# A change to a kernel

A Trainium2 kernel in raw Bass. Each change is traced through the code before it is run; then its result is given, and at the end why.

## The inputs

From the reference program:

~~~python
D_MODEL = 1024
BATCH = 1
SEQ = 1024
DEPTH = 1
D_MIX = D_MODEL
SSM_WIDTH = D_MIX // 2
SSM_GROUP = 16
SSM_GROUPS = SSM_WIDTH // SSM_GROUP
SSM_STATE = 64
MLA_HEADS = 4
QK_NOPE = 128
QK_ROPE = 64
QK_DIM = QK_NOPE + QK_ROPE
V_HEAD = 128
MLA_WIDTH = MLA_HEADS * V_HEAD
Q_LORA = 256
KV_LORA = 128
PLE_DIM = 256
ROPE_THETA = 10000.0
Q_BLOCK = 128
LN_EPS = 1e-5
RMS_EPS = 1e-6
DT_MIN = 1e-3
DT_MAX = 1e-1
MAX_POS_OFFSET = 4096
DEEPNORM_ALPHA = (2 * DEPTH) ** 0.25
DEEPNORM_BETA = (8 * DEPTH) ** -0.25
IN_SPLITS = (SSM_WIDTH, SSM_WIDTH, Q_LORA, KV_LORA, QK_ROPE, MLA_WIDTH)
D_IN = sum(IN_SPLITS)
IN_SPLIT_POINTS = tuple(int(v) for v in np.cumsum(IN_SPLITS)[:-1])
GRID_W = 64
HEAD_DIM = 64
N_HEADS_DIL = 8
N_HEADS_NA = 8
WIDTH_DIL = N_HEADS_DIL * HEAD_DIM
WIDTH_NA = N_HEADS_NA * HEAD_DIM
DIL_PATTERNS = ((128, 1), (512, 4), (2048, 16))
QUERY_BLOCK = 64
NA_ROWS_MAX = 8
NA_COLS = 16
T5_BUCKETS = 32
T5_MAX_DISTANCE = 1024
D_FF = 2816
CONV_WIDTH = 3
def setup_inputs(seed=0):
    out = dict(first_inputs(seed))
    for name, value in second_inputs(seed + 1).items():
        if name != "x":
            out[name + "_2"] = value
    return out
def setup_inputs(seed=0):
    import zlib
    import numpy as np
    out = dict(_drawn_inputs(seed))
    spreads = {}
    factors = {'a_re': 64.0,
     'a_im': 64.0,
     'log_dt': 64.0,
     'b_re': 64.0,
     'b_im': 64.0,
     'c_re': 64.0,
     'c_im': 64.0,
     'b_glu': 8.0,
     'q_norm_g': 8.0,
     'kv_norm_g': 8.0,
     'g_mix_2': 8.0,
     'g_ffn_2': 3.758,
     'conv_b_2': 8.0,
     'g_final_2': 2.704}
    for name, (base, spread) in spreads.items():
        noise = np.random.default_rng([zlib.crc32(name.encode()), seed]).standard_normal(out[name].shape)
        drawn = base * np.exp(spread * noise) if base else spread * noise
        out[name] = __import__('jax').numpy.asarray(drawn.astype(out[name].dtype))
    for name, factor in factors.items():
        out[name] = (out[name] * factor).astype(out[name].dtype)
    return out
~~~

## The kernel

This version passes the check below. Parts that the changes do not touch are left out, as marked.

~~~python
import math
from contextlib import ExitStack
import numpy as np
import concourse.bass as bass
from concourse import mybir
F32 = mybir.dt.float32
I32 = mybir.dt.int32
F32R = mybir.dt.float32r
ALU = mybir.AluOpType
ACT = mybir.ActivationFunctionType
P = 128
SEQ = 1024
D = 1024
FT = D // P
BANK = 512
# ... lines 16 to 35 left out
VEC = {}
# ... lines 37 to 48 left out
def program(nc, t, out):
    with ExitStack() as ctx:
        sems = {}
        def S(name):
            name = ONE_COUNT.get(name, (name, 0))[0]
            if name not in sems:
                sems[name] = ctx.enter_context(nc.semaphore(name))
            return sems[name]
# ... lines 57 to 65 left out
        def rounded_pages(name, a, n):
            return [nc.alloc_sbuf_tensor_at(f"{name}_{k}", [P, PAGE], F32R, offset=pages_at + at * PAGE * 4)[:, :]
                    for k, at in enumerate(range(a, a + n) if isinstance(a, int) else a)]
        ps = ctx.enter_context(nc.psum_tensor("ps", [P, 8, BANK], F32))
        def sb(name, cols, dt=F32):
            return ctx.enter_context(nc.sbuf_tensor(f"sb_{name}", [P, cols], dt))
        def page(a, n=1, off=0):
            return cols(a * PAGE + off, (a + n) * PAGE + off)
# ... lines 74 to 83 left out
        ada = sb("ada", 48)
# ... lines 85 to 92 left out
        def V(name, k):
            a, _ = VEC[name]
# ... lines 95 to 161 left out
        TEMPS_4 = (page(38), page(39), page(16))
        TEMPS_5 = (page(39), page(40), page(41))
        HV, HV2, H4 = pages(24, FT), pages(20, FT), pages(16, 4)
        X3, X4 = pages(12, FT), pages(4, FT)
# ... lines 166 to 205 left out
        TG_HIGH = [of_half(rounded(f"tg_high{i}", a, 2)) for i, a in enumerate((26, 22, 12))] + \
            [quarter(rounded("tg_high3", 4, 4).rearrange("p (k t) -> p k t", k=4), 0, 1)]
        TG_LOW = [of_half(rounded(f"tg_low{i}", a, 2)) for i, a in enumerate((20, 24, 14))] + \
# ... lines 209 to 215 left out
        T_HIGH = [of_half(rounded(f"t_high{i}", a, 2)) for i, a in enumerate((28, 32, 12))] + \
            [quarter(rounded("t_high3", 4, 4).rearrange("p (k t) -> p k t", k=4), 0, 1)]
        T_LOW = [of_half(rounded(f"t_low{i}", a, 2)) for i, a in enumerate((30, 40, 14))] + \
# ... lines 219 to 235 left out
        DVE_STEP = {n: i + 1 for i, n in enumerate((
# ... lines 237 to 247 left out
        def steps_of(items, per_turn, turns):
            out_, left = [], list(range(len(turns)))
# ... lines 250 to 301 left out
        def attention_dve(dve, A, bufs, items, per_turn, turns, scale, before):
            SBUF, PTB = bufs
            n, step, used = len(items), 0, 0
            for what in steps_of(items, per_turn, turns):
# ... lines 306 to 308 left out
                if isinstance(what, str):
                    _, dst, times = turns[int(what)]
# ... lines 311 to 402 left out
        def dl_pe(pe):
            for u in range(DL_UNITS + DL_OUT):
                if u < DL_UNITS:
                    hp, b = divmod(u, 8)
                    first = dl_window(b)[0]
                    if u >= 2:
                        pe.wait_ge(S("dil_scores_read"), 2 * (u - 1))
                    for i in range(2):
                        h = slice(64 * i, 64 * i + 64)
                        pe.matmul(ps[:, 2 * (u % 2) + i, 0:256], DQ[h, hp, b * P:(b + 1) * P],
                                  DK[h, hp, first:first + 256], start=True, stop=True)
# ... lines 414 to 517 left out
        def na_unit(u):
            hp, m = divmod(u, 8)
            first = max(m - 1, 0)
            return hp, m, 8 * first, min(m + 2, 8) - first
# ... lines 522 to 617 left out
        def na_pool(pool, then):
            pool.wait_ge(S("colm_landed"), 16)
            for u in range(NA_UNITS):
                hp, m, _, n = na_unit(u)
# ... lines 622 to 637 left out
        NORMS = {"ln_emb": 8, "kv_norm": 1, "q_norm": 2, "ln_1": 8, "rms_mix": 8, "rms_ffn": 8, "final": 8}
        def tiles_to(N, k):
            names = list(NORMS)
            return sum(NORMS[x] for x in names[:names.index(N)]) + k
        def norms_to(N):
            return list(NORMS).index(N) + 1
# ... lines 644 to 653 left out
        def spread_tiles(pe, x, bank=4):
# ... lines 655 to 658 left out
        def norm_pe(pe, N, kts, src, ones_, centered, T, ready=None, parts=FT):
# ... lines 660 to 666 left out
            for k in range(kts):
                pe.wait_ge(S("norm_square"), tiles_to(N, k + 1))
# ... lines 669 to 671 left out
        SUMMED = ("rms_ffn", "final")
        ADDED = {"rms_ffn": 4, "final": 4}
        def added_to(N, k):
            return FT - 2 + (ADDED["rms_ffn"] - 1) * SUMMED.index(N) + max(k, 1)
        def summed_to(N, k):
            return tiles_to("rms_ffn", 0) + (FT - ADDED["rms_ffn"]) * SUMMED.index(N) + k - ADDED[N] + 1
        def square_act(act, N, k, src, T):
            if k - 2 >= ADDED[N]:
                act.wait_ge(S("norm_square_used"), summed_to(N, k - 2))
            elif k >= 2:
                act.wait_ge(S("tile_added"), added_to(N, k - 2))
            act.activation(T[k % 2], src(k), ACT.Square).then_inc(S("norm_square"), 1)
        def square_dve(dve, N, k, T):
            if k == 0:
                return
            dve.wait_ge(S("norm_square"), squares_to(N, k + 1))
            if k >= 2:
                dve.wait_ge(S("tile_added"), added_to(N, k - 1))
            dve.tensor_tensor(T[2], T[0] if k == 1 else T[2], T[k % 2], ALU.add).then_inc(S("tile_added"), 1)
        def sum_pe(pe, N, T):
            pe.wait_ge(S("tile_added"), added_to(N, ADDED[N] - 1))
            sum_tiles(pe, 0, ones[:], T[2], True, False)
            for k in range(ADDED[N], FT):
                pe.wait_ge(S("norm_square"), squares_to(N, k + 1))
# ... lines 696 to 723 stand in the diff
            for j in range(4):
                at = slice(32 * j, 32 * j + 32)
# ... lines 726 to 740 stand in the diff
                .then_inc(S("tile_added"), 1)
        def final_root_act(act, i):
            act.wait_ge(S("norm_square_used"), final_summed(i))
            act.activation(FINAL_STD[i], FINAL_SUM[i], ACT.Sqrt, bias=eps[:, 1:2])\
                .then_inc(S("norm_std"), 1)
        def final_rstd_dve(dve, i):
            dve.wait_ge(S("norm_std"), norms_to("final") + i)
# ... lines 748 to 754 stand in the diff
            act.wait_ge(S("norm_square_used"), summed_to(N, FT - 1))
            act.activation(T[2][:, 256:512], ps[:, 0, 0:256], ACT.Sqrt, bias=eps[:, epscol:epscol + 1])\
                .then_inc(S("norm_std"), 1)
        def squares_act(act, N, kts, src, epscol, centered, T):
            for k in range(kts):
                if centered:
                    act.wait_ge(S("norm_centred"), centred_to(N, k + 1))
                if k >= 2:
                    act.wait_ge(S("norm_square_used"), tiles_to(N, k - 1))
                act.activation(T[k % 2], src(k), ACT.Square).then_inc(S("norm_square"), 1)
            act.wait_ge(S("norm_square_used"), tiles_to(N, kts))
            act.activation(T[2][:, 256:512], ps[:, 2, 0:256], ACT.Sqrt, bias=eps[:, epscol:epscol + 1])\
                .then_inc(S("norm_std"), 1)
        def norm_act(act, N, kts, src, dst, gain, bias, epscol, centered, T):
            squares_act(act, N, kts, src, epscol, centered, T)
            for k in range(kts):
                act.wait_ge(S("norm_scaled"), tiles_to(N, k + 1))
                if bias is None:
                    act.activation(dst(k), dst(k), ACT.Copy, scale=gain(k)).then_inc(S("norm_ready"), 1)
                else:
                    act.activation(dst(k), dst(k), ACT.Identity, scale=gain(k), bias=bias(k))\
                        .then_inc(S("norm_ready"), 1)
# ... lines 777 to 802 left out
        def scaled_to(what):
            return tiles_to("ln_1", 0) + [x for x in MIX_DVE if x[0] in "zm" and x[1:] != "ean"].index(what) + 1
        def y_ready(k, what="y"):
            return tiles_to("ln_1", 0) + [x for x in MIX_ACT if x[0] in "yh"].index((what, k)) + 1
        def squares_to(N, k):
            return tiles_to(N, k) - (FT if N in SUMMED else 0)
# ... lines 809 to 811 left out
        def latent_sums_pe(pe, i):
            pe.wait_ge(S("norm_square"), tiles_to("kv_norm", i + 1))
# ... lines 814 to 818 left out
        def latent_spread_pe(pe, N):
            pe.wait_ge(S("norm_rstd"), norms_to(N))
            if N == "q_norm":
                pe.wait_ge(S("norm_scaled"), tiles_to("kv_norm", 1))
# ... lines 823 to 831 left out
        def latent_square_act(act, i):
            if i:
                act.wait_ge(S("norm_square_used"), tiles_to("kv_norm", i))
            act.activation(TEMPS_2[i], latent(i)[0], ACT.Square).then_inc(S("norm_square"), 1)
        def latent_root_act(act, N, i):
            act.wait_ge(S("norm_square_used"), tiles_to("kv_norm", i + 1))
            at = 256 if N == "q_norm" else 0
            act.activation(LATENT_ROOT[N], ps[:, 7, at:at + 256], ACT.Sqrt, bias=eps[:, 1:2]).then_inc(S("norm_std"), 1)
        def latent_gain_act(act, i):
            x, _, gain = latent(i)
            act.wait_ge(S("norm_scaled"), tiles_to("kv_norm", i + 1))
            act.activation(x, x, ACT.Copy, scale=gain).then_inc(S("norm_ready"), 1)
# ... lines 844 to 859 left out
        def pp_products(pe, halves, ready=None):
            for n, (w_, x_) in enumerate(((W_PP_HIGH, PT_HIGH), (W_PP_LOW, PT_HIGH), (W_PP_HIGH, PT_LOW))):
                for s in halves:
# ... lines 863 to 865 left out
                    for kt in range(2):
                        at = kt * BANK + m % 4 * P
                        mm = pe.matmul(ps[:, PP_BANK[s], :], w_[:, m // 4, at:at + P],
                                       x_[:, kt, nt * BANK:(nt + 1) * BANK], start=n == 0 and kt == 0,
# ... lines 870 to 872 left out
        def embed_pe(pe):
# ... lines 874 to 896 left out
            for k in range(FT):
                if k == 3:
                    pp_products(pe, (10,))
                pe.wait_ge(S("norm_square"), k + 1)
# ... lines 901 to 922 left out
        def embed_act(act):
# ... lines 924 to 941 left out
            for k in range(FT):
# ... lines 943 to 945 left out
                act.activation(TEMPS_1[k % 2], XN[:, k, :], ACT.Square).then_inc(S("norm_square"), 1)
# ... lines 947 to 951 left out
            for k in range(FT):
                act.wait_ge(S("norm_scaled"), k + 1)
                act.activation(XH[k], XN[:, k, :], ACT.Identity, bias=V("ln_emb_b", k)).then_inc(S("norm_ready"), 1)
# ... lines 955 to 1011 left out
        FIRST, N_GATES = 2, 8
        class Blocks:
            def __init__(self, base, first, order, tile0, sum0, dve, dve0, act, act0):
                self.base, self.first, self.order = base, first, order
                self.at = {x: i for i, x in enumerate(self.order)}
                self.tiles, self.sums, self.paired = tile0 + 2 * first, sum0, base == B_WOUT2
                self.dve = {x: dve0 + i + 1 for i, x in enumerate(dve)}
                self.act = {x: act0 + i + 1 for i, x in enumerate(act)}
            def done(self, n, p):
                return self.tiles + self.at[n, p] + 1
            def summed(self, n, s):
                if self.paired:
                    return self.sums + 4 * (n // 2) + n % 2 + {3: 1, 2: 3}[s]
                return self.sums + 2 * (n - self.first) + {3: 1, 2: 2}[s]
# ... lines 1026 to 1072 left out
        OUT_PART = {x: H_MERGED + i + 1 for i, x in enumerate(OUT_PARTS)}
# ... lines 1074 to 1079 left out
        def parts_before(X):
            return nth(X.base + 2 * X.first - 1) + 1
# ... lines 1082 to 1095 left out
        DOWN_STEPS = [(1, 0), (1, 1), (2, 0), (2, 1)] + [(p, j) for j in range(2, DOWN_PAIRS) for p in (2, 1)] + \
            [(p, j) for j in range(DOWN_PAIRS) for p in (5, 6)] + [(p, j) for j in range(DOWN_PAIRS - 1) for p in (3, 7)] + \
            [(7, DOWN_PAIRS - 1), (3, DOWN_PAIRS - 1)] + [(4, j) for j in range(DOWN_PAIRS)]
        DOWN_AT = {x: i for i, x in enumerate(DOWN_STEPS)}
        N_STEPS = len(DOWN_STEPS)
# ... lines 1101 to 1112 left out
        DOWN_DVE = {x: len(gates_dve) + len(out_dve) + len(up_dve) + i + 1 for i, x in enumerate(down_dve)}
# ... lines 1114 to 1132 left out
        def down_weights(p, j):
            d = down_load(p, j)
            return half_of(down_second(d) if p == 4 else down_first(d), p in (2, 5, 3, 4))
        def down_input(p, j):
            return half_of(act_at(2 * j + (p in (2, 3, 4))), p in (7, 3))
# ... lines 1138 to 1140 left out
        def _(sp):
# ... lines 1142 to 1167 left out
            for b in [4, 5, 6, 7] + [x for j in range(8, 28, 2) for x in (j + 1, j)] + list(range(28, B_UKV)):
# ... lines 1169 to 1187 left out
            def stage(b0, per, its, srcs):
                for j, (src, cols) in enumerate(srcs(0)):
# ... lines 1190 to 1192 left out
                if its > 1:
                    kinds = KINDS[b0 - B_WOUT:b0 - B_WOUT + per]
                    more = {"w_split": kinds.count("split"), "raw_used": kinds.count("raw")}
                    with sp.Fori(1, its) as i:
                        for j, (src, cols) in enumerate(srcs(i)):
# ... lines 1198 to 1226 left out
            for hp in range(4):
                if hp >= 2:
                    sp.wait_ge(S("na_scores_read"), 16 * (hp - 1))
                for i in range(2):
                    for r in range(16):
                        first = min(max(r - 4, 0), 8)
                        src = bass.AP(t["rpb"].tensor, (15 * (2 * hp + i) + r - first) * P + 48, [[1, 8], [P, 8], [1, 24]])
                        sp.dma_start(NB[8 * r:8 * r + 8, hp % 2, i, 0, 8 - first:16 - first, :], src)\
# ... lines 1235 to 1277 left out
                    sp.wait_ge(S("spilled"), 32 + 16 * (n - 4))
                    sp.dma_start(act_spill[n - 4], ACTV[:, (n - 4) % 6, :]).then_inc(S("spilled"), 16)
            for d in range(4 * DOWN_PAIRS):
                turn, j = divmod(d, DOWN_PAIRS)
                upper = t["w_down"][(j + 8) % DOWN_PAIRS]
                lower = t["w_down"][DOWN_PAIRS + (j + 8) % DOWN_PAIRS]
                a, b, landed = down_first(d), down_second(d), S(f"w_landed{down_slot(d)}")
                if d < RING:
                    name, count = slot_free(B_DOWN + d)
                    sp.wait_ge(S(name), count)
                else:
                    sp.wait_ge(*down_freed(d - RING))
                if turn == 0:
                    sp.dma_start(a, upper).then_inc(landed, 16)
                elif turn == 1:
                    sp.dma_start(half_of(a, 0), half_of(upper, 0)).then_inc(landed, 16)
                    sp.dma_start(b, lower).then_inc(landed, 16)
                elif turn == 2:
                    sp.dma_start(a, upper).then_inc(landed, 16)
# ... lines 1297 to 1308 stand in the diff
        def _(pool):
            def ada_sum(a):
                b = ADA_BLOCKS[a]
                x = ring[:, b % RING, :]
                pool.wait_ge(S(f"w_landed{b % RING}"), 16 * (b // RING + 1))
                rows = x.rearrange("p (k n) -> p k n", k=FT)
                pool.tensor_tensor(rows, rows, csilu[:].unsqueeze(2).to_broadcast((P, FT, P)), ALU.mult)\
                    .then_inc(S("ada_step"), 1)
                for s, w in enumerate((512, 256)):
                    pool.wait_ge(S("ada_step"), 3 * a + s + 1)
                    pool.tensor_tensor(x[:, 0:w], x[:, 0:w], x[:, w:2 * w], ALU.add).then_inc(S("ada_step"), 1)
                pool.wait_ge(S("ada_step"), 3 * a + 3)
                pool.tensor_tensor(x[:, 0:P], x[:, 0:P], x[:, P:2 * P], ALU.add).then_inc(S("ada_summed"), 1)
            def in_low(i):
                pool.wait_ge(S("win_high"), i + 1)
                pool.tensor_tensor(IN_LOW[i], ring[:, IN_BLOCK[i] % RING, :], IN_HIGH[i].bitcast(F32), ALU.subtract)\
                    .then_inc(S("win_split"), 1)
            for i in range(3):
                pool.wait_ge(S("act_step"), ACT_STEP[f"w_pp_high{i}"])
# ... lines 1328 to 1483 left out
            def split_sums(X, free):
                split0 = parts_before(X)
                for s, (n, p) in enumerate(X.order):
# ... lines 1487 to 1512 left out
            for s in range(POOL_STEPS):
                high = W_DOWN[s % 4]
                pool.wait_ge(S("w_high"), down_high_done(s))
                pool.tensor_tensor(half_of(high, 1), down_weights(*DOWN_STEPS[s]), half_of(high, 0).bitcast(F32), ALU.subtract)\
                    .then_inc(S("w_split"), 1)
        @block.scalar
        def _(act):
# ... lines 1520 to 1684 left out
            def biased(k):
                act.wait_ge(S("norm_scaled"), scaled_to(("z", k)))
                act.activation(HV[:, k, :], X2[:, k, :], ACT.Identity, bias=V("ln_b", k)).then_inc(S("norm_ready"), 1)
# ... lines 1688 to 1700 left out
            def mixed_high(k):
                act.wait_ge(S("norm_scaled"), scaled_to(("m", k)))
                act.activation(HH[k], X2[:, k, :], ACT.Identity, scale=gains[:, k:k + 1], bias=ada[:, k:k + 1])\
                    .then_inc(S("norm_ready"), 1)
                if k >= 4:
                    act.wait_ge(S("h_split"), k - 3)
                act.activation(H4[:, k % 4, :], X2[:, k, :], ACT.Identity, scale=gains[:, k:k + 1], bias=ada[:, k:k + 1])\
# ... lines 1708 to 1799 left out
            for s in range(1, n_parts + 1):
                n, p = GATES.order[s - 1]
                first, last = n == FIRST, n == N_GATES - 1
                if p == 1:
                    partial(GATES, n, 1, P1_G, None if first else GATES.dve["c11", n - 1])
                    if first:
# ... lines 1806 to 1808 left out
                elif p == 6:
                    partial(GATES, n, 6, U2_G, None if first else GATES.dve["c12", n - 1])
                elif p == 7:
                    partial(GATES, n, 7, U3_G, None if first else GATES.dve["c22", n - 1])
# ... lines 1813 to 1864 left out
            for k in range(FT):
                act.wait_ge(S("norm_scaled"), tiles_to("rms_ffn", k + 1))
                act.activation(HH[k], HV2[:, k, :], ACT.Identity, scale=gains[:, 8 + k:9 + k], bias=ada[:, 24 + k:25 + k])\
                    .then_inc(S("h_high"), 1)
            for k in range(FT):
                act.activation(HV2[:, k, :], HV2[:, k, :], ACT.Identity, scale=gains[:, 8 + k:9 + k],
                               bias=ada[:, 24 + k:25 + k]).then_inc(S("norm_ready"), 1)
            def down_high(s):
# ... lines 1873 to 1875 left out
                else:
                    act.wait_ge(S("down_used"), s - 3)
# ... lines 1878 to 1881 left out
                act.activation(half_of(W_DOWN[s % 4], 0), down_weights(p, j), ACT.Copy).then_inc(S("w_high"), 1)
# ... lines 1883 to 1888 left out
                act.activation(half_of(A_DOWN[s % 4], 0), down_input(p, j), ACT.Copy).then_inc(S("ffn_high"), 1)
# ... lines 1890 to 1971 left out
            act.activation(stat[:, 0:1], eps[:, 1:2], ACT.Sqrt)
            for s in range(4, N_STEPS):
                p, j = DOWN_STEPS[s]
                down_high(s)
                if p == 2 and 3 <= j < 7:
                    if j == 5:
                        act.wait_ge(S("block_dve"), UP.dve["right_v", N_UP - 1])
                    bring_back(j + 1)
                elif (p, j) == (1, 7):
                    act.dma_start(X4[:, 0:4, :], x_spill[:, 0:4, :]).then_inc(S("back"), 16)
                elif (p, j) == (5, 0):
                    act.dma_start(X4[:, 4:8, :], x_spill[:, 4:8, :]).then_inc(S("landed3"), 16)
                elif p == 6 and 2 <= j < 6:
                    final_square_act(act, j - 2)
                elif (p, j) == (4, 2):
                    for q in range(4, 8):
                        final_square_act(act, q)
                elif p == 4 and 3 <= j < 5:
                    for q in range(2):
# ... lines 1991 to 1999 stand in the diff
            def link(ins):
                chain[0] += 1
                ins.then_inc(S("dve_chain"), 1)
                dve.wait_ge(S("dve_chain"), chain[0])
            def tt(o, a, b, op):
                link(dve.tensor_tensor(o, a, b, op))
            def reduce_angle(a, n):
                link(dve.tensor_scalar(n, a, 1.0 / _TWO_PI, ROUND, ALU.mult, ALU.add))
                link(dve.tensor_scalar(n, n, ROUND, None, ALU.subtract))
                for part in (TP1, TP2, TP3):
                    link(dve.scalar_tensor_tensor(a, n, -part, a, ALU.mult, ALU.add))
                link(dve.tensor_scalar(a, a, PI_IN, -PI_IN, ALU.min, ALU.max))
            def cmul(ore, oim, are, aim, bre, bim, t1):
                tt(ore, are, bre, ALU.mult)
                tt(t1, aim, bim, ALU.mult)
                tt(ore, ore, t1, ALU.subtract)
                tt(oim, are, bim, ALU.mult)
                tt(t1, aim, bre, ALU.mult)
                tt(oim, oim, t1, ALU.add)
# ... lines 2019 to 2073 left out
            for k in range(FT):
                dve.wait_ge(S("norm_ready"), tiles_to("ln_emb", k + 1))
# ... lines 2076 to 2255 left out
            for weights, x in ((SUM_G2, small[:, 272:280]), (SUM_GB, small[:, 280:288])):
                link(dve.tensor_copy(weights, x.unsqueeze(2).to_broadcast((P, FT, 32))))
            dve.wait_ge(S("pp_back"), 16)
            for i in range(2):
                for j in range(4):
# ... lines 2261 to 2266 left out
                    if 0 < m < FT - 1:
                        if m > 1:
                            dve.wait_ge(S("tile_added"), m - 1)
                        dve.tensor_tensor(X2_SUM, X2_SUM if m > 1 else X2[:, 0, :], X2[:, m, :], ALU.add)\
                            .then_inc(S("tile_added"), 1)
            def modulation_1():
                dve.wait_ge(S("ada_read"), 3)
                tt(ada[:, 0:32], ada_raw[:, 0:32], VV("b_ada")[:, 0:32], ALU.add)
                link(dve.scalar_tensor_tensor(gains[:, 0:8], ada[:, 8:16], 1.0, VV("g_mix"), ALU.add, ALU.mult))
# ... lines 2276 to 2289 left out
            def mean_square():
                dve.wait_ge(S("norm_square_used"), tiles_to("rms_mix", FT))
# ... lines 2292 to 2306 left out
            def mixed_norm(k):
                dve.wait_ge(S("norm_stat_read"), 4)
                dve.wait_ge(S("norm_ready"), y_ready(k))
# ... lines 2310 to 2343 left out
            tt(ada[:, 32:48], ada_raw[:, 32:48], VV("b_ada")[:, 32:48], ALU.add)
            link(dve.scalar_tensor_tensor(gains[:, 8:16], ada[:, 32:40], 1.0, VV("g_ffn"), ALU.add, ALU.mult))
# ... lines 2346 to 2360 left out
            def gate_t(i, x, terms):
                for j, (op, y) in enumerate(terms):
# ... lines 2363 to 2412 left out
            def out_sum(n, p, what, tile, t):
                dve.wait_ge(S("tile_done"), OUT.done(n, p))
                first = {"b": "p1", "u3": "c22", "c12": "u2"}
                if what in first:
                    dve.wait_ge(S("block_dve"), OUT.dve[first[what], n])
                m, bank = 2 * n + tile, up_bank(n) + {1: 0, 6: 0, 7: 0, 4: 0, 2: 1, 5: 2, 3: 2}[p]
                x = X3[:, m, t * BANK:(t + 1) * BANK]
                dve.scalar_tensor_tensor(x, ps[:, bank, :], ada[:, 16 + m:17 + m], x, ALU.mult, ALU.add)\
# ... lines 2421 to 2496 left out
            low(H_FFN, lambda k: HV2[:, k, :], lambda k: dve.wait_ge(S("norm_ready"), tiles_to("rms_ffn", k + 1)))
# ... lines 2498 to 2518 left out
            def down_weight_low(s):
                high = W_DOWN[s % 4]
                dve.wait_ge(S("w_high"), down_high_done(s))
                dve.tensor_tensor(half_of(high, 1), down_weights(*DOWN_STEPS[s]), half_of(high, 0).bitcast(F32), ALU.subtract)\
                    .then_inc(S("block_sum"), 1)
            def down_low(s):
# ... lines 2525 to 2528 left out
                dve.tensor_tensor(half_of(high, 1), down_input(*DOWN_STEPS[s]), half_of(high, 0).bitcast(F32), ALU.subtract)\
                    .then_inc(S("ffn_split"), 1)
            def down_pair(j):
                (b11, b12), (b21, b22) = ([half_of(act_at(2 * j + i), h) for h in range(2)] for i in range(2))
# ... lines 2533 to 2537 left out
            def down_t1_t3(j):
                b11, b12, _, b22 = down_pair(j)
# ... lines 2540 to 2542 left out
            def down_t2(j):
                t1, _, _, b22 = down_pair(j)
                dve.wait_ge(S("ffn_split"), DOWN_AT[5, j] + 1)
                down_sum("t2", j, t1, b22, t1, ALU.subtract)
            def down_t4(j):
                t2, _, b21, _ = down_pair(j)
                down_sum("t4", j, b21, b21, t2, ALU.subtract, "t2")
            def down_s1_s2(j):
                d = down_load(5, j)
                a11, s1 = half_of(down_first(d), 0), half_of(down_first(d), 1)
                a21, a22 = half_of(down_second(d), 0), half_of(down_second(d), 1)
# ... lines 2554 to 2556 left out
            def down_s3_s2(j):
                d = down_load(7, j)
                a11, a21, a22 = half_of(down_first(d), 0), half_of(down_second(d), 0), half_of(down_second(d), 1)
# ... lines 2560 to 2562 left out
            def down_s4(j):
                d = down_load(7, j)
                a12, s2 = half_of(down_first(d), 1), half_of(down_second(d), 1)
                down_sum("s4", j, a12, a12, s2, ALU.subtract, "s2_later")
            def down_out(used, bank, row, h, given):
                for m in range(4):
                    x = half_of(X4[:, 4 * row + m, :], h)
                    if m == 0 or used == N_STEPS - 3:
                        dve.wait_ge(S("down_used"), used + m)
                    if given:
                        dve.wait_ge(S("x4_ready"), given + m)
                    dve.scalar_tensor_tensor(x, ps[:, bank + m, :], ada[:, 40 + 4 * row + m:41 + 4 * row + m], x,
                                             ALU.mult, ALU.add).then_inc(S("x4_ready"), 1)
# ... lines 2576 to 2622 left out
            for j in range(DOWN_PAIRS):
                if j == 1:
                    dve.wait_ge(S("back"), 48)
                    down_out(DOWN_AT[2, DOWN_PAIRS - 1] + 1, 4, 0, 0, 0)
                down_low(DOWN_AT[5, j])
                if j == 1:
                    down_out(DOWN_AT[1, DOWN_PAIRS - 1] + 1, 0, 0, 0, 1)
# ... lines 2630 to 2638 left out
            for j in range(DOWN_PAIRS):
                if j == 1:
                    dve.wait_ge(S("landed3"), BACK_FROM[3] + 48)
                    down_out(DOWN_AT[5, DOWN_PAIRS - 1] + 1, 4, 1, 1, 0)
                first, second = sorted(DOWN_AT[p, j] for p in (3, 7))
                down_low(first)
                if j == 1:
                    down_out(DOWN_AT[6, DOWN_PAIRS - 1] + 1, 0, 0, 1, 0)
                if j + 1 < DOWN_PAIRS:
                    down_s3_s2(j + 1)
                    down_s4(j + 1)
                else:
                    down_t4(0)
                down_low(second)
            for j in range(DOWN_PAIRS):
                if j == 2:
                    down_out(DOWN_AT[7, DOWN_PAIRS - 1] + 1, 0, 1, 1, 9)
                elif j == 3:
                    down_out(DOWN_AT[3, DOWN_PAIRS - 1] + 1, 4, 0, 1, 13)
                elif j == 4:
                    for q in range(5, 8):
                        final_add_dve(dve, q)
                elif j == 5:
                    for q in range(8, 12):
                        final_add_dve(dve, q)
                elif j == 8:
                    final_rstd_dve(dve, 0)
# ... lines 2666 to 2677 stand in the diff
                pe.wait_ge(S(f"w_landed{b % RING}"), 16 * (b // RING + 1) if q is None else q * 16 + 16)
            def tile(bank, slot, rhs, kts=FT, at=0, start=True, stop=True, k0=0, step=P, give_back=False, ready=None,
                     between=None):
                for k in range(kts):
                    if ready:
                        ready(k)
                    if between and k == kts // 2:
                        between()
                    for nt in range(2):
                        mm = pe.matmul(ps[:, bank + nt, :], ring[:, slot, at + k * step:at + k * step + P],
                                       rhs(k0 + k)[:, nt * BANK:(nt + 1) * BANK],
                                       start=start and k == 0, stop=stop and k == kts - 1)
                        if give_back and k == 0 and nt == 0:
                            mm.then_inc(S("w_used"), 1)
                return mm
            def ada_column(a, back):
                pe.wait_ge(S("ada_summed"), a + 1)
                a0, n = [x for x in ADA_STAGES if x[0] <= a][-1]
                if a == a0 and a > 0:
# ... lines 2697 to 2705 left out
            def products(bank, w_high, w_low, high, low, give_back=None, ready=None, between=None, step=None, columns={}):
                for k in range(FT):
# ... lines 2708 to 2713 left out
                    for n, (w_, x_) in enumerate(((w_high, high), (w_high, low), (w_low, high))):
                        for nt in range(2):
                            mm = pe.matmul(ps[:, bank + nt, :], w_[:, k * P:(k + 1) * P],
                                           x_[k][:, nt * BANK:(nt + 1) * BANK],
# ... lines 2718 to 2726 left out
            def in_products(bank, parts, x_, start=False, stop=False, ready=None, between=None):
                for k in range(FT):
# ... lines 2729 to 2732 left out
                    for n, w_ in enumerate(parts):
                        for nt in range(2):
                            mm = pe.matmul(ps[:, bank + nt, :], w_[:, k * P:(k + 1) * P],
                                           x_[k][:, nt * BANK:(nt + 1) * BANK], start=start and k == 0 and n == 0,
                                           stop=stop and k == FT - 1 and n == len(parts) - 1)
                return mm
            def in_first():
                for i in range(IN_FIRST):
# ... lines 2741 to 2749 left out
                    if i == 0:
                        in_products(0, (IN_HIGH[0], IN_LOW[0]), XH, start=True, ready=lambda k:
                                    pe.wait_ge(S("norm_ready"), tiles_to("ln_emb", k + 1))).then_inc(S("win_low_used"), 1)
# ... lines 2753 to 2842 left out
            pe.wait_ge(S("norm_ready"), tiles_to("kv_norm", 1))
# ... lines 2844 to 2854 left out
            for m in range(4):
                if m == 0:
                    pe.wait_ge(S("norm_scaled"), tiles_to("q_norm", 2))
# ... lines 2858 to 2865 left out
            pe.wait_ge(S("norm_ready"), tiles_to("q_norm", 2))
# ... lines 2867 to 2909 left out
            def split_with_ada(base, a0, done, free, before, high, low, first, ready, columns):
                for m in range(first, 8):
# ... lines 2912 to 2924 left out
            for m in range(2):
                pe.wait_ge(S("w_split"), nth(B_WPG + 2 * m) + 1)
                pe.wait_ge(S("u_ready"), 7 + m)
                for k in range(FT):
                    if m == 0:
                        pe.wait_ge(*T("u_high", k + 1))
                    for i, w_ in enumerate(w_parts_1(B_WPG + 2 * m)):
                        for nt in range(2):
                            pe.matmul(ps[:, 2 * m + nt, :], w_[:, k * P:(k + 1) * P], UH[k][:, nt * BANK:(nt + 1) * BANK],
# ... lines 2934 to 2949 left out
            pe.wait_ge(S("tile_added"), FT - 2)
# ... lines 2951 to 2957 left out
            for k in range(FT):
                pe.wait_ge(S("norm_square"), tiles_to("ln_1", k + 1))
# ... lines 2960 to 2977 left out
            def values_turned(A, s):
                if A == "na":
                    src, bank = lambda j: VTR[:, j, s * P:(s + 1) * P], 5 + s % 2
                else:
# ... lines 2982 to 2984 left out
                    else:
                        first = P * (s - 7) - 64 if s < 15 else (0, 1, 6, 7)[s - 15] * P
                        src = lambda j: DVT[:, j, first:first + P]
# ... lines 2988 to 3010 left out
            def values(A, base):
                def products_of(b, k, j, parts):
                    n, at = nth(base + b), k * BANK + j * P
                    for w_, x_ in parts:
                        for nt in range(2):
                            mm = pe.matmul(ps[:, 2 * j + nt, :], WR[n % 2 + w_][:, at:at + P],
                                           x_[2 * b + k][:, nt * BANK:(nt + 1) * BANK],
                                           start=b == 0 and k == 0 and w_ == 0 and x_ is HH,
                                           stop=b == 3 and k == 1 and w_ == 2)
                            if b > 0 and k == 0 and j == 0 and w_ == 0 and x_ is HH and nt == 0:
                                mm.then_inc(S("w_used"), 1)
                    return mm
                for b in range(4):
                    pe.wait_ge(S("w_split"), nth(base + b) + 1)
                    if A == "dil" and b == 0:
                        for k in range(2):
                            pe.wait_ge(S("norm_ready"), y_ready(k, "h"))
# ... lines 3028 to 3062 left out
            def block_products(X, inputs, free):
                for s, (n, p) in enumerate(X.order):
# ... lines 3065 to 3081 left out
                    for k in range(4):
                        high, low = block_input(X, p, k)
                        for q, (at, x) in enumerate(((0, high), (0, low), (BANK, high))):
# ... lines 3085 to 3102 left out
            for m in range(8):
# ... lines 3104 to 3110 left out
                for k in range(FT):
                    if m == 0:
                        pe.wait_ge(S("h_split"), H_BRANCH + k + 1)
                    for q, (w_, x_) in enumerate(((0, BH), (0, BL), (2, BH))):
                        for nt in range(2):
                            mm = pe.matmul(ps[:, bank + k // 4 * 2 + nt, :], WR[n % 2 + w_][:, k * P:(k + 1) * P],
                                           x_[k][:, nt * BANK:(nt + 1) * BANK],
# ... lines 3118 to 3133 left out
            for s, (n, p) in enumerate(OUT.order):
# ... lines 3135 to 3143 left out
                for k in range(4):
# ... lines 3145 to 3149 left out
                    for q, (at, x) in enumerate(((0, high), (0, low), (BANK, high))):
# ... lines 3151 to 3156 left out
            def up_first():
                for m in range(2):
                    pe.wait_ge(S("w_split"), nth(B_UP + m) + 1)
                    for k in range(FT):
                        pe.wait_ge(S("h_high"), H_FFN + k + 1)
                        for i, w_ in enumerate(w_parts_up(m)):
                            for nt in range(2):
                                mm = pe.matmul(ps[:, 2 * m + nt, :], w_[:, k * P:(k + 1) * P],
                                               HH[k][:, nt * BANK:(nt + 1) * BANK], start=k == 0 and i == 0, stop=False)
                    mm.then_inc(S("up_low_used"), 1)
                for k in range(FT):
                    pe.wait_ge(S("h_split"), H_FFN + k + 1)
                    for m in range(2):
                        for nt in range(2):
                            mm = pe.matmul(ps[:, 2 * m + nt, :], w_parts_up(m)[0][:, k * P:(k + 1) * P],
                                           HL[k][:, nt * BANK:(nt + 1) * BANK], start=False, stop=k == FT - 1)
                            if k == FT - 1 and m and nt == 0:
                                mm.then_inc(S("w_used"), 1)
                        if k == FT - 1:
                            mm.then_inc(S("tile_done"), 1)
                pe.wait_ge(S("norm_scaled"), tiles_to("rms_ffn", FT))
            up_first()
            for half in range(2):
                n = nth(B_UP + 2 + half)
                pe.wait_ge(S("w_split"), n + 1)
# ... lines 3182 to 3193 stand in the diff
            def down_ready(s):
                pe.wait_ge(*down_split(s))
                pe.wait_ge(S("ffn_split"), s + 1)
            free = {5: 0, 6: 4, 3: 8, 7: 12, 4: 16}
            for s in range(N_STEPS - 4):
                p, j = DOWN_STEPS[s]
                down_ready(s)
                if s in (0, 2):
                    last = N_UP - 2 + s // 2
                    pe.wait_ge(S("block_act"), UP.act["c21", last])
                    pe.wait_ge(S("block_dve"), UP.dve["c12", last])
                for m in range(4):
                    if p in free and j == 0:
                        pe.wait_ge(S("x4_ready"), free[p] + m + 1)
                    mm = down(s, m)
                mm.then_inc(S("down_used"), 1)
# ... lines 3210 to 3223 stand in the diff
    from concourse import mybir as _mybir
    from concourse.bass_utils import run_bass_kernel_spmd as _run
    g = {k: _np.asarray(v) for k, v in inputs.items()}
    def tiled(w, m=P):
        K, M = w.shape
        return _np.ascontiguousarray(w.reshape(K // P, P, M // m, m).transpose(2, 1, 0, 3)
                                     .reshape(M // m, P, K // P * m))
    def cols(v):
        return v.reshape(-1, P).T
    def halves(w):
        K, M = w.shape
        return w.reshape(K, M // 64, 2, 32)[:, :, ::-1].reshape(K, M)
    w_in = g["w_in"][0]
    xs, gs, cq, ckv, kr, gm = _np.split(w_in, _np.cumsum([512, 512, 256, 128, 64]).tolist(), axis=1)
    uq = g["w_uq"][0].reshape(256, MLA_HEADS, 192)
    uq_plain, uq_rot = uq[:, :, :P].reshape(256, 512), uq[:, :, P:].reshape(256, 256)
    ukv = g["w_ukv"][0].reshape(P, MLA_HEADS, 256)
    ukv = _np.concatenate([ukv[:, :, :P].reshape(P, 512), ukv[:, :, P:].reshape(P, 512)], axis=1)
    def pairs(a):
# ... lines 3243 to 3310 left out
~~~

## The check

Each version is built for the chip and then run in the instruction-level simulator with its race detector on. The run must end, and the outputs must be finite and agree with the reference within bounds. A version can fail by a data race, a semaphore race, a deadlock, NaN or inf, wrong values, a read of memory that it has not written, or a refusal by the build. The simulator fills memory that was never written with NaN and refuses most reads of bytes that still belong to an earlier tile. The race detector takes semaphore waits and drains, with what follows from them, as order. Queue order serves between TensorE's matmuls and transposes, except in the row-tile case below; on another engine it does not order a compute instruction's write after an earlier compute instruction's read, whatever the distance. It also counts as data races, when nothing orders them, two engines on one PSUM bank and 32-partition quadrant, reads included; two matmuls from different row tiles of one tiling mode into one bank and quadrant; and two Pool instructions in which different Q7 cores both read or both write the same 16 partitions, the cores being counted from each operand's start partition. A wait on an engine's compute instruction covers its earlier compute instructions. Most reads of SBUF or PSUM bytes last written under another tensor's name are refused, padding included.

## Change 1, to the kernel above

~~~diff
--- before.py
+++ after.py
@@ -696,28 +696,34 @@
                 sum_tiles(pe, 0, ones[:], T[k % 2], False, k == FT - 1).then_inc(S("norm_square_used"), 1)
             pe.wait_ge(S("norm_rstd"), norms_to(N))
             spread_tiles(pe, T[2][:, 256:512]).then_inc(S("norm_spread"), 1)
-        FINAL_HALVES = (1, 0)
-        FINAL_SUM, FINAL_STD = [ps[:, 4 * (1 - i), 2 * P:3 * P] for i in range(2)], [page(17)[:, i * P:(i + 1) * P] for i in range(2)]
-        FINAL_SPREAD = [ps[:, 4 * (1 - i):4 * (1 - i) + 4, 0:P] for i in range(2)]
+        FINAL_PARTS = ((BANK, BANK), (0, BANK // 2), (BANK // 2, BANK // 2))
+        FINAL_STD = [page(17)[:, i * P:i * P + n // 4] for i, (_, n) in enumerate(FINAL_PARTS)]
+        FINAL_SUM = [ps[:, 4, 2 * P:3 * P], ps[:, 5, 2 * P:2 * P + 64], ps[:, 0, 2 * P:2 * P + 64]]
+        FINAL_SPREAD = [ps[:, 4:8, 0:P], ps[:, 4:8, 3 * P:3 * P + 64], ps[:, 0:4, 0:64]]
         FINAL_SQUARES = [page(38 + m // 2)[:, m % 2 * BANK:m % 2 * BANK + BANK] for m in range(4)]
-        FINAL_TILES = [(k, 0) for k in range(4)] + [(k, 1) for k in (4, 5, 6, 7, 0, 1, 2, 3)] + [(k, 0) for k in range(4, 8)]
-        FINAL_GIVEN = [5, 6, 7, 8, 17, 18, 19, 20, 21, 22, 23, 24, 25, 26, 27, 28]
+        FINAL_TILES = [(k, 0, BANK) for k in range(4)] + [(k, BANK, BANK) for k in (4, 5, 6, 7, 0, 1, 2, 3)] + \
+            [(k, a, BANK // 2) for a in (0, BANK // 2) for k in range(4, 8)]
+        FINAL_GIVEN = [5, 6, 7, 8] + list(range(17, 33))
         FINAL_ADDED = FT - 2 + ADDED["rms_ffn"] - 1
+        def final_square(q):
+            _, a, n = FINAL_TILES[q]
+            return FINAL_SQUARES[q % 4][:, a % BANK:a % BANK + n]
         def half_of(x, h):
             return x[:, h * BANK:(h + 1) * BANK]
         def final_summed(i):
             return tiles_to("rms_ffn", 0) + FT - ADDED["rms_ffn"] + 1 + i
         def final_sum_pe(pe, i):
-            h = FINAL_HALVES[i]
+            a, n = FINAL_PARTS[i]
+            g = n // 4
             pe.wait_ge(S("tile_added"), FINAL_ADDED + 10)
-            pe.wait_ge(S("x4_ready"), 25 if i else 24)
-            terms = [half_of(TEMPS_4[2], h)] + (FINAL_SQUARES if i else [])
+            pe.wait_ge(S("x4_ready"), (24, 24, 29)[i])
+            terms = [TEMPS_4[2][:, a:a + n]] + ([final_square(8 + 4 * i + q) for q in range(4)] if i else [])
             for q, x in enumerate(terms):
                 if q:
-                    pe.wait_ge(S("norm_square"), squares_to("final", 0) + 12 + q)
+                    pe.wait_ge(S("norm_square"), squares_to("final", 0) + 8 + 4 * i + q)
                 for j in range(4):
                     mm = pe.matmul(FINAL_SUM[i][32 * j:32 * j + 32, :], ones[:, 0:32],
-                                   x[:, P * j:P * j + P], start=q == 0, stop=q == len(terms) - 1)
+                                   x[:, g * j:g * j + g], start=q == 0, stop=q == len(terms) - 1)
             mm.then_inc(S("norm_square_used"), 1)
         def final_spread_pe(pe, i):
             pe.wait_ge(S("norm_rstd"), norms_to("final") + i)
@@ -726,15 +732,15 @@
                 mm = pe.matmul(FINAL_SPREAD[i][:, j, :], pick[at, :], FINAL_STD[i][at, :], start=True, stop=True)
             mm.then_inc(S("norm_spread"), 1)
         def final_square_act(act, q):
-            k, h = FINAL_TILES[q]
+            k, a, n = FINAL_TILES[q]
             act.wait_ge(S("x4_ready"), FINAL_GIVEN[q])
             if q >= 4:
-                act.wait_ge(S("tile_added"), FINAL_ADDED + (3 if q < 8 else (4, 4, 5, 6)[q - 8] if q < 12 else q - 5))
-            act.activation(FINAL_SQUARES[q % 4], half_of(X4[:, k, :], h), ACT.Square).then_inc(S("norm_square"), 1)
+                act.wait_ge(S("tile_added"), FINAL_ADDED + (3 if q < 8 else (4, 4, 5, 6)[q - 8] if q < 12 else 10))
+            act.activation(final_square(q), X4[:, k, a:a + n], ACT.Square).then_inc(S("norm_square"), 1)
         def final_add_dve(dve, q):
-            h, first = FINAL_TILES[q][1], q in (1, 5)
+            a, first = FINAL_TILES[q][1], q in (1, 5)
             dve.wait_ge(S("norm_square"), squares_to("final", 0) + q + 1)
-            y = half_of(TEMPS_4[2], h)
+            y = TEMPS_4[2][:, a:a + BANK]
             if not first:
                 dve.wait_ge(S("tile_added"), FINAL_ADDED + (q - 1 if q < 4 else q - 2))
             dve.tensor_tensor(y, FINAL_SQUARES[0] if first else y, FINAL_SQUARES[q % 4], ALU.add)\
@@ -748,7 +754,8 @@
             dve.reciprocal(FINAL_STD[i], FINAL_STD[i]).then_inc(S("norm_rstd"), 1)
         def final_scale_dve(dve, i, k):
             dve.wait_ge(S("norm_spread"), norms_to("final") + i)
-            x = half_of(X4[:, k, :], FINAL_HALVES[i]).rearrange("p (j t) -> p j t", j=4)
+            a, n = FINAL_PARTS[i]
+            x = X4[:, k, a:a + n].rearrange("p (j t) -> p j t", j=4)
             dve.scalar_tensor_tensor(x, x, V("g_final", k), FINAL_SPREAD[i], ALU.mult, ALU.mult)\
                 .then_inc(S("norm_ready"), 1)
         def root_act(act, N, T, epscol):
@@ -1297,12 +1304,12 @@
                     sp.dma_start(b, lower).then_inc(landed, 16)
                 else:
                     sp.dma_start(half_of(b, 1), half_of(lower, 1)).then_inc(landed, 16)
-            for i, h in enumerate(FINAL_HALVES):
+            for i, (a, n) in enumerate(FINAL_PARTS):
                 for k in range(FT):
                     sp.wait_ge(S("norm_ready"), tiles_to("final", 8 * i + k + 1))
-                    sp.dma_start(out[k * P:(k + 1) * P, h * BANK:(h + 1) * BANK], half_of(X4[:, k, :], h))\
+                    sp.dma_start(out[k * P:(k + 1) * P, a:a + n], X4[:, k, a:a + n])\
                         .then_inc(S("out_written"), 16)
-            sp.wait_ge(S("out_written"), 16 * 2 * FT)
+            sp.wait_ge(S("out_written"), 16 * len(FINAL_PARTS) * FT)
         def ada_given(a):
             return a + 1 if a < 16 else a - 15
         @block.gpsimd
@@ -1991,9 +1998,10 @@
                         final_square_act(act, 2 * j + 2 + q)
                 elif (p, j) == (4, 6):
                     final_root_act(act, 0)
-            for q in range(12, 16):
-                final_square_act(act, q)
-            final_root_act(act, 1)
+            for i in (1, 2):
+                for q in range(4):
+                    final_square_act(act, 8 + 4 * i + q)
+                final_root_act(act, i)
         @block.vector
         def _(dve):
             chain = [0]
@@ -2666,12 +2674,27 @@
                 down_low(DOWN_AT[4, j])
                 if j + 1 < DOWN_PAIRS:
                     down_t4(j + 1)
+            def down_last(i, m):
+                a, n = FINAL_PARTS[i]
+                dve.wait_ge(S("down_used"), N_STEPS - 4 + 4 * (i - 1) + m + 1)
+                x = X4[:, 4 + m, a:a + n]
+                dve.scalar_tensor_tensor(x, ps[:, m, a:a + n], ada[:, 44 + m:45 + m], x,
+                                         ALU.mult, ALU.add).then_inc(S("x4_ready"), 1)
+            for k in range(4):
+                final_scale_dve(dve, 0, k)
+            for m in range(4):
+                down_last(1, m)
+                final_scale_dve(dve, 0, 4 + m)
+            final_rstd_dve(dve, 1)
+            for m in range(3):
+                down_last(2, m)
             for k in range(FT):
-                final_scale_dve(dve, 0, k)
-            down_out(N_STEPS - 3, 0, 1, 0, 0)
-            final_rstd_dve(dve, 1)
+                if k == 6:
+                    down_last(2, 3)
+                final_scale_dve(dve, 1, k)
+            final_rstd_dve(dve, 2)
             for k in range(FT):
-                final_scale_dve(dve, 1, k)
+                final_scale_dve(dve, 2, k)
         @block.tensor
         def _(pe):
             def block_landed(b, q=None):
@@ -3182,12 +3205,13 @@
                 products(4 + 2 * half, *w_parts_up(2 + half), HH, HL, "w_used").then_inc(S("tile_done"), 1)
             block_products(UP, {5: H_UP + 1, 6: H_UP + 2, 7: H_UP + 3, 4: H_UP + 4},
                            ("block_dve", (UP.dve["right_g", 0], UP.dve["right_g", 1])))
-            def down(s, m):
+            def down(s, m, a=0, n=BANK):
                 p = DOWN_STEPS[s][0]
                 weights, x = W_DOWN[s % 4], A_DOWN[s % 4]
                 for q, (w_, x_) in enumerate(((0, 0), (0, 1), (1, 0))):
-                    mm = pe.matmul(ps[:, (4 if p in (2, 5, 3) else 0) + m, :],
-                                   weights[:, w_ * BANK + m * P:w_ * BANK + (m + 1) * P], half_of(x, x_),
+                    mm = pe.matmul(ps[:, (4 if p in (2, 5, 3) else 0) + m, a:a + n],
+                                   weights[:, w_ * BANK + m * P:w_ * BANK + (m + 1) * P],
+                                   x[:, x_ * BANK + a:x_ * BANK + a + n],
                                    start=DOWN_STEPS[s] in ((1, 0), (2, 0), (5, 0)) and q == 0, stop=q == 2,
                                    skip_group_check=True)
                 return mm
@@ -3210,14 +3234,19 @@
                 if (p, j) == (4, 4):
                     final_sum_pe(pe, 0)
             final_spread_pe(pe, 0)
-            for m in range(4):
-                for s in range(N_STEPS - 4, N_STEPS):
-                    if m == 0:
-                        down_ready(s)
-                    mm = down(s, m)
-                mm.then_inc(S("down_used"), 1)
-            final_sum_pe(pe, 1)
-            final_spread_pe(pe, 1)
+            for i in (1, 2):
+                for m in range(4):
+                    for s in range(N_STEPS - 4, N_STEPS):
+                        if i == 1 and m == 0:
+                            down_ready(s)
+                        mm = down(s, m, *FINAL_PARTS[i])
+                    mm.then_inc(S("down_used"), 1)
+                    if (i, m) == (2, 1):
+                        final_sum_pe(pe, 1)
+                    elif (i, m) == (2, 2):
+                        final_spread_pe(pe, 1)
+            final_sum_pe(pe, 2)
+            final_spread_pe(pe, 2)
 def kernel(**inputs):
     import numpy as _np
     import concourse.bacc as _bacc
~~~

### Trace

1. The diff, hunk by hunk.
- Constants: two halves become three parts, (512,512), (0,256), (256,256). `FINAL_SUM` goes to banks 4, 5, 0; `FINAL_SPREAD` to banks 4-7 cols 0:128, banks 4-7 cols 384:448, banks 0-3 cols 0:64. `FINAL_STD` takes page 17 cols 0:128, 128:192, 256:320. `FINAL_TILES` has 20 entries.
- `final_sum_pe`: waits on `x4_ready` 24, 24, 29, and on `norm_square` for four squares per late part.
- `final_square_act`, `final_add_dve`, `final_scale_dve`: column ranges come from the parts.
- SP: 24 stores instead of 16.
- ACT tail: two rounds of four squares and a root.
- DVE tail: `down_last(i, m)` replaces `down_out`, interleaved with scaling.
- PE: `down` takes a column range; the last four steps run over cols 0:256 of banks 0-3, then over cols 256:512, with sum 1 and spread 1 inserted.

2. Counts of `x4_ready`. `down_out` is called for passes 2, 1, 5, 6, 7, 3, four increments each, so it stands at 24 before the tail. `down_last(1, m)` makes 25 to 28 and `down_last(2, m)` makes 29 to 32. `FINAL_GIVEN` is 5-8, then 17-32: q=4..7 get 17-20, q=8..11 get 21-24, q=12..15 get 25-28, q=16..19 get 29-32. That is 20 values for 20 tiles. Consistent.

3. Counts of `tile_added`. Adds run for q=1,2,3 and q=5..11, three plus seven, hence the 10 in `FINAL_ADDED + 10`. Squares q=12..19 wait for 10, so the four buffers have been read by every add before reuse. Squares 12..15 write cols 0:256 of the buffers and 16..19 write cols 256:512, so they do not overlap. For q<12, `a % BANK` is 0 and n is 512, as before. In `final_sum_pe`, `8 + 4 * i + q` with q from 1 to 4 gives 13..16 for i=1 and 17..20 for i=2, one past each square's index. The rhs list uses `final_square(8 + 4 * i + q)` with q from 0: 12..15 and 16..19. These match.

4. Does the tail deadlock? PE runs spread 0, then (1,0)..(1,3), (2,0), (2,1), then sum 1. Sum 1 needs squares 12..15, which need `x4_ready` 28, which needs `down_last(1,3)`, whose wait is `down_used` N_STEPS-4+3+1 = N_STEPS, given after (1,3). The DVE's scaling before that needs only spread 0. After (2,2) PE does spread 1, which waits for `final_rstd_dve(dve, 1)`; that needs ACT's root 1, which needs sum 1. DVE then does `down_last(2,0..2)`, needing `down_used` up to N_STEPS+3, incremented before spread 1. `down_last(2,3)` needs (2,3), which follows spread 1 on PE. Sum 2 needs `x4_ready` 29 and squares up to 19, which need 32, given at k=6 of the scaling. No cycle.

5. Accumulation. The last four steps have j from DOWN_PAIRS-4 of pass 4, not in the start list, so `start` is False and the columns add onto bits set by earlier full-bank writes. `start=True` in sum 1 clears bits of bank 5 and spread 1 clears those of banks 4-7; nothing accumulates there afterwards except sum 1 itself, complete by then. Sum 2 clears bank 0 after its down products are done. Values hold so far.

6. PSUM bank ownership of banks 0-3. PE writes bank m over cols 0:256:
`mm = down(s, m, *FINAL_PARTS[i])` with `mm.then_inc(S("down_used"), 1)`.
DVE reads it with
`dve.scalar_tensor_tensor(x, ps[:, m, a:a + n], ada[:, 44 + m:45 + m], x, ...)` after `dve.wait_ge(S("down_used"), N_STEPS - 4 + 4 * (i - 1) + m + 1)`.
For (1,0) the wait is N_STEPS-3, so the read of bank 0, cols 0:256, follows PE's (1,0).
The question is whether PE's (2,0), writing bank 0, cols 256:512, waits for that read. Between (1,0) and (2,0) PE runs (1,1), (1,2), (1,3), with no wait, because `down_ready(s)` runs only under `if i == 1 and m == 0`. At (2,0) the same condition is false, so no wait is issued either. Even the waits in `down_ready` are on weight and activation splits, taken before (1,0) finished.
Thus PE's write to bank 0 and the DVE's read of bank 0 have no order. The columns are disjoint, but the Trainium skill's PSUM page says that TensorE and VectorE collide by bank and 32-partition quadrant, at different addresses too, and both accesses cover all four quadrants. The check counts this as a data race.

7. Could some other path order it? The first later PE wait is `pe.wait_ge(S("tile_added"), FINAL_ADDED + 10)` and `x4_ready` 24 in `final_sum_pe(pe, 1)`, which come after (2,1). They are after the write in question, and neither value implies 25. DVE also has `final_scale_dve(dve, 0, 0..3)` before `down_last(1,0)`, which makes the read later, near PE's second sweep. The pairs (2,1) against `down_last(1,1)` are open in the same way; (2,2) and (2,3) follow sum 1's wait for squares 12..15, hence for `x4_ready` 28, so they are closed.

8. Banks 4-7. Sum 1's first term writes bank 5 cols 256:320 after only `x4_ready` 24. DVE's `final_scale_dve(dve, 0, k)` reads `FINAL_SPREAD[0]`, banks 4-7, at that time: the scalings of k=0..3 come after 24 is reached and nothing on PE waits for them first. A second unordered pair in bank 5. The last scaling, k=7, comes after increment 28, so even the later terms of sum 1 and ACT's root read of bank 5 are not ordered with it.
Spread 1 is safe: `final_rstd_dve(dve, 1)` follows the scaling on DVE.

9. Banks 0-3 at the end. Sum 2 in bank 0 waits for 29, so `down_last(2,0)` has read it. Spread 2 waits for rstd 2, which is after all scaling of part 1 and after `down_last(2,3)`. These close.

10. Operands and stores. Column slices of 64 and 256 stay within a bank, output quadrants start at 32j, and `FINAL_STD` needs cols up to 320 of page 17. Stores wait on `norm_ready` 8i+k+1, and the final count is 16·3·8 over 24 stores. No refusal is visible.

11. Weighing. The counts, accumulation and wait graph hold. The PE sweep over cols 256:512 re-enters banks 0 and 1 with no wait for the DVE's reads of cols 0:256, and this lack of order holds on every schedule; bank 5 repeats the fault shortly after. The forecast is a data race by PSUM bank conflict between TensorE and VectorE, bank 0 the first candidate.

Verdict before the run: it fails with a data race (chance of passing: 3 in 100).

### Result

The version failed with a data race.

~~~text
PsumBankConflict: PSUM bank conflict (core 0): PE WRITE(ps) and the earlier DVE READ(ps) both use PSUM bank 0, partitions 0-31, and nothing orders them: the earlier instruction is DVE instruction #1689 and engine PE is only synchronized with DVE instructions through #1684.
Prior Instruction I-9014 : DVE TensorScalarPtr wait:S[down_used]>=74 out=[dt.float32@front_set+8192:[[12288, 128], [1, 256]]] in=[dt.float32@ps_set:[[4096, 128], [1, 256]], dt.float32@sb_ada_set+44:[[48, 128], [1, 1]], dt.float32@front_set+8192:[[12288, 128], [1, 256]]] op0=AluOpType.mult reverse0=False op1=AluOpType.add reverse1=False apply_transpose=False is_tensor_scalar_addr=False is_scalar_tensor_tensor=True is_tensor_tensor_scan=False negate_second_output=False  update:S[x4_ready]++1
Current Instruction I-20294 :  PE Matmult out=[dt.float32@ps_set+256:[[4096, 128], [1, 256]]] in=[dt.float32r@ffn_parts_1_139_set+256:[[1024, 128], [1, 256]], dt.float32r@w_parts_2_75_set:[[1024, 128], [1, 128]]] start_tensor_calc=False stop_tensor_calc=False tile_size=(128, 128) tile_position=(0, 0) 
~~~

## Trying a fix

Step 6 found it: DVE #1689, bank 0 columns 0:256, `down_used` 74, is `down_last(1, 0)`; the PE Matmult at `ps_set+256` opens `(2, 0)`. Before each `(2, m)`, PE needs `x4_ready` `25 + m`. Step 8's bank 5 pair needs `norm_ready` through the eighth part-0 scaling.

~~~diff
--- before.py
+++ after.py
@@ -718,4 +718,6 @@
             pe.wait_ge(S("tile_added"), FINAL_ADDED + 10)
             pe.wait_ge(S("x4_ready"), (24, 24, 29)[i])
+            if i == 1:
+                pe.wait_ge(S("norm_ready"), tiles_to("final", FT))
             terms = [TEMPS_4[2][:, a:a + n]] + ([final_square(8 + 4 * i + q) for q in range(4)] if i else [])
             for q, x in enumerate(terms):
@@ -3237,4 +3239,6 @@
             for i in (1, 2):
                 for m in range(4):
+                    if i == 2:
+                        pe.wait_ge(S("x4_ready"), 25 + m)
                     for s in range(N_STEPS - 4, N_STEPS):
                         if i == 1 and m == 0:
~~~

Each second sweep now follows the DVE read of its own bank, and sum 1 follows every part-0 scaling that reads bank 5. Both waits need only `(1, 0)` to `(1, 3)` and spread 0, which PE issues earlier, so no cycle appears. SP already waits for the same `norm_ready` count. The remaining risk is a hidden ordering fault in the later parts or in left-out lines; the printed counts favour a pass. Chance of passing: 88 in 100.

The patched version passed the check.

The pass confirms that the two waits suffice together; neither was tested alone, and the patched version was not run on a chip. It cures the fault: the second sweep of a bank can no longer overlap the DVE's first read of that bank, while work on different banks may still overlap. The new waits before `(2, 2)` and `(2, 3)` add no order, since sum 1, issued before `(2, 2)`, already implied `x4_ready` 28.

## Why change 1 failed

The check and the Trainium skill's PSUM page go by bank and 32-partition quadrant, so disjoint columns protect nothing. Before the change the last four steps swept each of banks 0-3 once, and sum 1 entered bank 0 only at `x4_ready` 25; bank 5 took no late sum. On a chip, that page says, overlapping accesses raise an error and mostly corrupt the read. Whether these overlap in time is not shown.

The trace in hindsight. The forecast was right, and step 6 decided it: the same instruction pair, bank and missing wait as in the message. Step 7 rightly limits the open pairs to `(2, 0)` and `(2, 1)`.

Step 8's second fault, in bank 5, was not reported; the one message printed is of bank 0. The patched version orders that pair too, but no run showed it by itself. Its pass bears out steps 2 to 5 on counts, accumulation and the wait graph in the simulator.

Step 5 takes the last four steps to belong to pass 4. The printed lists give `N_STEPS` as seven times `DOWN_PAIRS`, and the wait of 74 is `N_STEPS - 3`, so there are 77 steps and 11 pairs, and the last four have j from 7 to 10.

To carry over. Accesses of two engines to one PSUM bank and 32-partition quadrant need an order from waits or drains, even at different columns and even when both are reads. When a sweep of matmuls is split into column ranges, check that some wait, direct or implied, puts TensorE's return to a bank after the other engine's read of the first range.
